# A change to a kernel

A Trainium2 kernel in Tile. Each change is traced through the code before it is run; then its result is given, and at the end why.

## The inputs

From the reference program:

~~~python
D_MODEL = 1024
BATCH = 1
SEQ = 512
DEPTH = 2
HEAD_DIM = 64
NSA_HEADS = 8
NSA_KV_GROUPS = 1
NSA_HPG = NSA_HEADS // NSA_KV_GROUPS
SB_HEADS = 4
SB_HEAD_DIM = 128
ROPE_THETA = 500000.0
ROT_DIM = HEAD_DIM // 4
CMP_BLOCK = 32
CMP_STRIDE = 16
CMP_HIDDEN = 256
SEL_BLOCK = 64
SEL_TOP_N = 8
WINDOW = 512
Q_BLOCK = 128
D_FF = 4 * D_MODEL
RMS_EPS = 1e-6
NSA_W = NSA_HEADS * HEAD_DIM
KV_W = NSA_KV_GROUPS * HEAD_DIM
SB_W = SB_HEADS * SB_HEAD_DIM
IN_W = NSA_W + 6 * KV_W + 3 * NSA_HEADS + 3 * SB_W + 2 * D_MODEL
kernel_name = 'hybrid_nsa_stickbreaking_sqrelu_block'
_drawn_inputs = setup_inputs
def setup_inputs(seed: int = 0) -> dict:
    key = jax.random.key(seed)
    ks = jax.random.split(key, 12)
    f32 = jnp.float32
    def nrm(k, shape, fan_in):
        return jax.random.normal(k, shape, f32) * (fan_in ** -0.5)
    x = jax.random.normal(ks[0], (BATCH, SEQ, D_MODEL), f32)
    positions = jnp.broadcast_to(jnp.arange(SEQ, dtype=jnp.int32)[None, :], (BATCH, SEQ))
    norm_g = 1.0 + 0.05 * jax.random.normal(ks[1], (DEPTH, 4, D_MODEL), f32)
    w_in = nrm(ks[2], (DEPTH, D_MODEL, IN_W), D_MODEL)
    cmp_pe = 0.5 * jax.random.normal(ks[3], (DEPTH, 2, CMP_BLOCK, HEAD_DIM), f32)
    cmp_w1 = nrm(ks[4], (DEPTH, 2, CMP_BLOCK * HEAD_DIM, CMP_HIDDEN), CMP_BLOCK * HEAD_DIM)
    cmp_w2 = nrm(ks[5], (DEPTH, 2, CMP_HIDDEN, HEAD_DIM), CMP_HIDDEN)
    w_nsa_o = nrm(ks[6], (DEPTH, NSA_W, D_MODEL), NSA_W)
    w_sb_o = nrm(ks[7], (DEPTH, SB_W, D_MODEL), SB_W)
    w_out = nrm(ks[8], (DEPTH, D_MODEL, D_MODEL), D_MODEL)
    w_ff1 = nrm(ks[9], (DEPTH, D_MODEL, D_FF), D_MODEL)
    w_ff2 = nrm(ks[10], (DEPTH, D_FF, D_MODEL), D_FF)
    return {'x': x, 'positions': positions, 'norm_g': norm_g, 'w_in': w_in, 'cmp_pe': cmp_pe,
            'cmp_w1': cmp_w1, 'cmp_w2': cmp_w2, 'w_nsa_o': w_nsa_o, 'w_sb_o': w_sb_o,
            'w_out': w_out, 'w_ff1': w_ff1, 'w_ff2': w_ff2}
def setup_inputs(seed=0):
    import zlib
    import numpy as np
    out = dict(_drawn_inputs(seed))
    spreads = {}
    factors = {}
    for name, (base, spread) in spreads.items():
        noise = np.random.default_rng([zlib.crc32(name.encode()), seed]).standard_normal(out[name].shape)
        drawn = base * np.exp(spread * noise) if base else spread * noise
        out[name] = __import__('jax').numpy.asarray(drawn.astype(out[name].dtype))
    for name, factor in factors.items():
        out[name] = (out[name] * factor).astype(out[name].dtype)
    return out
~~~

## The kernel

This version passes the check below. Parts that the changes do not touch are left out, as marked.

~~~python
import numpy as np
from contextlib import ExitStack
import concourse.bass as bass
import concourse.tile as tile
from concourse import mybir
from concourse._compat import with_exitstack
F32 = mybir.dt.float32
F32R = mybir.dt.float32r
I32 = mybir.dt.int32
AF = mybir.ActivationFunctionType
# ... lines 11 to 17 stand in the diff
KT = D // P
DEPTH = 2
EPS = 1e-6
NEG = -1e30
QT = T // P
NC = 31
SHUF = list(range(8, 16)) + list(range(0, 8)) + list(range(16, 32))
C_MASK, C_IDENT, C_CM, C_COL, C_W = 0, 640, 768, 896, 904
# ... lines 26 to 33 left out
def layer_kernel(ctx, tc, xT, pos, gvec, tri, consts, smalls, w_in, w1, w_o, w_out, ff1, ff2, out):
    nc = tc.nc
    V, S, G, E = nc.vector, nc.scalar, nc.gpsimd, nc.tensor
    cp = ctx.enter_context(tc.tile_pool(name="cp", bufs=1))
    sp = ctx.enter_context(tc.tile_pool(name="sp", bufs=1))
    pp = ctx.enter_context(tc.tile_pool(name="pp", bufs=2, space=PSUM))
    dp = ctx.enter_context(tc.tile_pool(name="dp", bufs=1, space=bass.MemoryType.DRAM))
    xsave = dp.tile([P, KT, T], F32, name="xsave")
    BUFS = {"L": 20, "Q": 12, "P": 12, "pt": 4, "t": 4, "f": 4, "sig": 4, "act": 16, "st": 1, "sq": 1, "R": 2}
    def big(tag, name, dt=F32):
        return sp.tile([P, T], dt, tag=tag, bufs=BUFS[tag], name=name)
    def half(name):
        return sp.tile([P, 256], F32, tag="sv", bufs=3, name=name)
    def psum(tag, name):
        return pp.tile([P, T], F32, tag=tag, bufs=2, name=name)
    bank = [0]
    def any_bank(name):
        bank[0] += 1
        return psum(("d", "s", "t", "o")[bank[0] % 4], name)
# ... lines 53 to 58 left out
    mask = cst[:, C_MASK:C_MASK + 640]
    zero = cst[:, C_MASK:C_MASK + 512]
    ident = cst[:, C_IDENT:C_IDENT + P]
    cmask = cst[:, C_CM:C_CM + P].rearrange("p (q c) -> p q c", c=32)
    col = lambda i: cst[:, C_COL + i:C_COL + i + 1]
    invf, sgn, rowvis, one_c = col(0), col(1), col(2), col(3)
# ... lines 65 to 68 left out
    trin = cp.tile([P, P], F32R, name="trin")
    onen = cp.tile([P, P], F32R, name="onen")
    rc = cp.tile([P, P], F32R, name="rc")
# ... lines 72 to 76 left out
        S.activation(trin, tr, AF.Copy, scale=-1.0)
        S.activation(onen, ones, AF.Copy, scale=-1.0)
        S.activation(rc, ones, AF.Copy, scale=0.0)
# ... lines 80 to 92 left out
        S.activation(n, ang, AF.Sin, scale=0.5)
        S.activation(s4, ang, AF.Sin, scale=0.25)
# ... lines 95 to 105 left out
    def gsub(out, a, b):
        G.tensor_tensor(out, a, b, ALU.subtract)
    class Weight:
        def __init__(self, src, tag="w", sub=None):
            raw = sp.tile([P, 1024], F32, tag="wr", bufs=2, name="w_raw")
            nc.sync.dma_start(raw, src)
            if tag == "w":
                h = sp.tile([P, 1024], F32R, tag="wh", bufs=3, name="w_hi")
# ... lines 114 to 123 left out
        def hi(self, k, w=P):
            c = k * w
            return self.h[c // 512][:, c % 512:c % 512 + w]
        def lo(self, k, w=P):
            c = k * w
            return self.l[c // 512][:, c % 512:c % 512 + w]
    def split(hi, lo, src):
        S.activation(hi, src, AF.Copy)
        V.tensor_tensor(lo, src, hi.bitcast(F32), ALU.subtract)
    def three(ps, w, k, act, first, last):
        ah, al = act
        E.matmul(ps, w.hi(k), ah, start=first, stop=False)
        E.matmul(ps, w.hi(k), al, start=False, stop=False)
        return E.matmul(ps, w.lo(k), ah, start=False, stop=last)
    def dense(ps, w, acts, k0=0):
        n = len(acts)
        for k in range(n):
            three(ps, w, k0 + k, acts[k], k == 0, k == n - 1)
    HALVES = (slice(0, 256), slice(256, 512))
# ... lines 143 to 153 stand in the diff
    def rstd_fin(R, acc, c):
        n = c.stop - c.start
        ss = psum("t", "ss")[:, 0:n]
        E.matmul(ss, ones, acc, start=True, stop=True)
        v = half("var")
        y = R[:, c]
        S.activation(y, ss, AF.Ln, scale=1.0 / D, bias=eps_c)
        V.tensor_scalar(v, ss, 1.0 / D, EPS, ALU.mult, ALU.add)
        S.activation(y, y, AF.Exp, scale=-0.5)
        V.tensor_tensor(acc, y, y, ALU.mult)
        V.scalar_tensor_tensor(v, acc, -0.5, v, ALU.mult, ALU.mult)
        V.scalar_tensor_tensor(y, v, 1.5, y, ALU.add, ALU.mult)
    def xsplit(act, xk, g, c):
        h, l = act[0][:, c], act[1][:, c]
        S.activation(h, xk[:, c], AF.Copy, scale=g)
        V.scalar_tensor_tensor(l, xk[:, c], g, h.bitcast(F32), ALU.mult, ALU.subtract)
    def sq_add(acc, src, first, c, eng):
        n = c.stop - c.start
        if first:
            S.activation(acc, src, AF.Square)
        else:
            sq = big("sq", "sq")[:, 0:n]
            S.activation(sq, src, AF.Square)
# ... lines 177 to 212 stand in the diff
                G.tensor_tensor(x[k][:, c], t, xo[k], ALU.add)
                if nxt is not None:
# ... lines 215 to 226 stand in the diff
        V.stream_shuffle(sh, q, SHUF)
        G.tensor_tensor(dst, q, cosT, ALU.mult)
        V.tensor_tensor(sh, sh, sinT, ALU.mult)
        V.tensor_tensor(dst, dst, sh, ALU.add)
    def stack(q, parity, dst):
# ... lines 232 to 235 left out
    class Compress:
        def __init__(self, l, i, R, ps, sml):
# ... lines 238 to 245 left out
            src = kc[:, 0:496].rearrange("p (c k two) -> p k two c", k=8, two=2)
            src2 = kc[:, 16:512].rearrange("p (c k two) -> p k two c", k=8, two=2)
            V.tensor_tensor(blk[:, 0:8, 0:NC], src[:, :, 0, :], pe[:, 0:8, None].to_broadcast([P, 8, NC]), ALU.add)
            V.tensor_tensor(blk[:, 8:16, 0:NC], src2[:, :, 0, :], pe[:, 8:16, None].to_broadcast([P, 8, NC]), ALU.add)
            self.hl = [big("L", f"bhl{i}{j}", F32R).rearrange("p (k s c) -> p k s c", s=2, c=32) for j in range(2)]
            for j in range(2):
# ... lines 252 to 286 stand in the diff
                for j in range(2):
                    E.matmul(po[0:64, 0:32], w2(j), ht[:, 32 * j:32 * j + 32], start=(j == 0), stop=(j == 1))
                S.activation(rc[0:64, 0:32], po[0:64, 0:32], AF.Copy)
                V.tensor_tensor(rc[0:64, 32:64], po[0:64, 0:32], rc[0:64, 0:32].bitcast(F32), ALU.subtract)
                S.activation(rc[64:128, 64:128], rc[0:64, 0:64].bitcast(F32), AF.Copy)
                return rc
            for j in range(2):
                E.matmul(po[0:32, 0:64], ht[:, 32 * j:32 * j + 32], w2(j), start=(j == 0), stop=(j == 1))
            vc = cp.tile([32, P], F32R, tag="vc", bufs=1, name="vc")
# ... lines 296 to 314 stand in the diff
        if l == 0:
            constants(*tab)
# ... lines 317 to 340 stand in the diff
        V.tensor_tensor(gts[0:24], gts[0:24], R[0:24], ALU.mult)
        gate = cp.tile([P, 96], F32, tag="gate", name="gate")
        K1 = [big("L", "K1s", F32R), big("L", "K1w", F32R)]
        K2 = [big("L", "K2s", F32R), big("L", "K2w", F32R)]
        def keys():
# ... lines 346 to 353 left out
        V2 = [big("L", f"V2{b}", F32R).rearrange("p (k s d) -> p k s d", s=2, d=64) for b in range(2)]
        def values():
            pt = psum("t", "v_t")
# ... lines 357 to 359 left out
            for b in range(2):
                S.activation(V2[b][:, :, 0, :], pv[:, :, b, :], AF.Copy)
                V.tensor_tensor(V2[b][:, :, 1, :], pv[:, :, b, :], V2[b][:, :, 0, :].bitcast(F32), ALU.subtract)
            pt = psum("t", "g_t")
            for qt in range(QT):
                E.transpose(pt[:, 24 * qt:24 * qt + 24], gts[0:24, P * qt:P * qt + P], ident[0:24, 0:24])
            S.activation(gate, pt[:, 0:96], AF.Exp, scale=-1.0)
# ... lines 367 to 374 stand in the diff
            rope(qr, q, "f", tab)
            for j in range(2):
                xr = big("L", f"xr{a}{j}", F32R)
                stack(qr, j, xr)
                Xs.append(xr)
            ph, pl = big("P", "qph", F32R), big("P", "qpl", F32R)
            split(ph, pl, q)
            plain.append((ph, pl))
        def scores(a, Sc):
            pc = psum("s", "sc")
            for qt in range(QT):
                for i in range(2):
# ... lines 387 to 411 stand in the diff
            V.tensor_reduce(cm, Sc, AX.X, ALU.max)
            V.tensor_tensor(Sc, Sc, cm[:, :, :, None].to_broadcast(b4), ALU.subtract)
            S.activation(Sc, Sc, AF.Exp, scale=0.125)
            cs = cp.tile([P, QT, 4], F32, tag="cs8", bufs=2, name="cs8")
            V.tensor_reduce(cs, Sc, AX.X, ALU.add)
            V.reciprocal(cs, cs)
# ... lines 418 to 572 stand in the diff
            wo = Weight(w_o[l, m])
            pa = psum("o", "ya")
            dense(pa, wo, o_nsa)
            V.tensor_tensor(sig[0], pa, sig[0], ALU.mult)
            pb = psum("o", "yb")
            dense(pb, wo, o_sb, k0=4)
            V.tensor_tensor(sig[1], pb, sig[1], ALU.mult)
            V.tensor_tensor(sig[0], sig[0], sig[1], ALU.add)
            tg = "Q" if m < 6 else "L"
# ... lines 582 to 589 stand in the diff
            ps = any_bank("wout")
# ... lines 591 to 597 stand in the diff
            hs = []
            def relu2(m, ps):
                r = big("t", "relu")
                V.scalar_tensor_tensor(r, ps, 0.0, R, ALU.max, ALU.mult)
                S.activation(r, r, AF.Square)
                tg = "Q" if m < 6 else "L"
# ... lines 604 to 620 stand in the diff
            for m in range(KT if c < 3 else 5):
                ps = any_bank("ff2")
                dense(ps, Weight(ff2[l, c, m]), hs)
                if c == 0:
                    V.tensor_copy(ffa[m], ps)
                else:
# ... lines 627 to 644 stand in the diff
    c[:, C_MASK + 512:C_MASK + 640] = np.where(p[None, :] <= p[:, None], 0.0, NEG)
    c[:, C_IDENT:C_IDENT + P] = np.eye(P)
    t = np.arange(T).reshape(QT, P)
    cl = 16 * np.arange(32) + 31
    cm = np.where(cl[None, None, :] <= t[:, :, None], 0.0, NEG)
# ... lines 650 to 661 left out
def _layout(x, positions, norm_g, w_in, cmp_pe, cmp_w1, cmp_w2, w_nsa_o, w_sb_o, w_out, w_ff1, w_ff2):
    L = DEPTH
    xT = x[0].T.reshape(KT, P, T).transpose(1, 0, 2)
# ... lines 665 to 667 left out
    ng = w_in[:, :, 896:920].reshape(L, KT, P, 24).transpose(0, 2, 1, 3).reshape(L, P, 192)
    smalls = np.concatenate([pe, w2, ng], axis=2)
    kv = lambda i: np.arange(512 + 64 * i, 576 + 64 * i)
    cols = [np.concatenate([kv(0), kv(1)]), np.concatenate([kv(2), kv(4)]), np.concatenate([kv(3), kv(5)])]
# ... lines 672 to 679 left out
    w1 = cmp_w1.reshape(L, 2, 4, 4, P, 256).transpose(0, 1, 2, 4, 3, 5)
# ... lines 681 to 688 left out
def kernel(**inputs):
# ... lines 690 to 694 left out
    for name, a in host.items():
        arrays[f"in_{name}_dram"] = a
        args.append(nc.dram_tensor(f"in_{name}_dram", a.shape, mybir.dt.from_np(a.dtype), kind="ExternalInput").ap())
    args.append(nc.dram_tensor("out_0_dram", (P, KT, T), F32, kind="ExternalOutput").ap())
# ... lines 699 to 703 left out
~~~

## The check

Each version is built for the chip and then run in the instruction-level simulator with its race detector on. The run must end, and the outputs must be finite and agree with the reference within bounds. A version can fail by a data race, a semaphore race, a deadlock, NaN or inf, wrong values, a read of memory that it has not written, or a refusal by the build. The simulator fills memory that was never written with NaN and refuses most reads of bytes that still belong to an earlier tile. Tile gives a tile its slot at its first write; tiles of one tag take their slots in the order in which the code first writes them, while other ready work may be reordered; a deadlock over slots is found when the kernel is built. The race detector takes semaphore waits and drains, with what follows from them, as order. Queue order serves between TensorE's matmuls and transposes, except in the row-tile case below; on another engine it does not order a compute instruction's write after an earlier compute instruction's read, whatever the distance. It also counts as data races, when nothing orders them, two engines on one PSUM bank and 32-partition quadrant, reads included; two matmuls from different row tiles of one tiling mode into one bank and quadrant; and two Pool instructions in which different Q7 cores both read or both write the same 16 partitions, the cores being counted from each operand's start partition. A wait on an engine's compute instruction covers its earlier compute instructions. Most reads of SBUF or PSUM bytes last written under another tensor's name are refused, padding included.

## Change 1, to the kernel above

~~~diff
--- before.py
+++ after.py
@@ -11,7 +11,9 @@
 ALU = mybir.AluOpType
 AX = mybir.AxisListType
 PSUM = bass.MemoryType.PSUM
-PRIO = 2000
+LEAD = 2
+FILL_NSA = 4
+FILL_SB = (3, 3)
 P = 128
 T = 512
 D = 1024
@@ -143,11 +145,10 @@
     FULL = (slice(0, 512),)
     def cols(acts, c):
         return [(h[:, c], l[:, c]) for h, l in acts]
-    def dense_head(group, acts, halves):
-        for c in halves:
-            for k in range(KT):
-                for ps, w in group:
-                    three(ps[:, c], w, k, (acts[k][0][:, c], acts[k][1][:, c]), k == 0, k == KT - 1)
+    def head_step(group, acts, c, ks):
+        for k in ks:
+            for ps, w in group:
+                three(ps[:, c], w, k, (acts[k][0][:, c], acts[k][1][:, c]), k == 0, k == KT - 1)
     def gcol(l, n, k):
         c = (l * 4 + n) * KT + k
         return gv[:, c:c + 1]
@@ -177,36 +178,35 @@
             eng.tensor_tensor(acc, acc, sq, ALU.add)
     def new_acts():
         return [(big("act", f"ah{k}", F32R), big("act", f"al{k}", F32R)) for k in range(KT)]
-    def tail(l, n, mixed, acc, psrc, group, acts, prev, src, nxt):
+    def tail(l, n, mixed, acc, load, acts, prev, src, nxt, head):
+        group = (5, 6, 7)
         na = new_acts() if nxt is not None else None
-        ws = {}
-        pst = {}
         R = big("R", "Rpost")
         R2 = big("R", "Rpre") if nxt is not None else None
-        for hf, c in enumerate(HALVES):
-            xo = []
-            if src is not None:
-                for j in range(4):
-                    t = big("sig", "x_old").rearrange("p (a t) -> p a t", a=2)
-                    nc.sync.dma_start(t, src[:, 2 * j:2 * j + 2, c])
-                    xo += [t[:, 0, :], t[:, 1, :]]
-                if hf == 0:
-                    for k in range(KT):
-                        x[k] = big("L", f"x{k}")
+        ws = [load(m) for m in group]
+        pst = [psum("s" if m == 7 else "o", f"tail{m}") for m in group]
+        def products(hf, i):
+            c = HALVES[hf]
+            dense(pst[i][:, c], ws[i], cols(acts, c))
+        def evacuate(hf, i):
+            c = HALVES[hf]
+            m, ps = group[i], pst[i][:, c]
+            if prev is None:
+                V.tensor_copy(mixed[m][:, c], ps)
             else:
-                xo = [x[k][:, c] for k in range(KT)]
-            for m in group:
-                if hf == 0:
-                    ws[m] = psrc(m)
-                    pst[m] = psum("o" if m != group[-1] else "s", f"tail{m}")
-                ps = pst[m][:, c]
-                dense(ps, ws[m], cols(acts, c))
-                if prev is None:
-                    V.tensor_copy(mixed[m][:, c], ps)
-                else:
-                    V.tensor_tensor(mixed[m][:, c], ps, prev[m][:, c], ALU.add)
-                sq_add(acc[:, c], mixed[m][:, c], False, c, V)
-            rstd_fin(R, acc[:, c], c)
+                V.tensor_tensor(mixed[m][:, c], ps, prev[m][:, c], ALU.add)
+            sq_add(acc[:, c], mixed[m][:, c], False, c, V)
+        def old(hf):
+            if src is None:
+                return [x[k][:, HALVES[hf]] for k in range(KT)]
+            r = []
+            for j in range(4):
+                t = big("sig", "x_old").rearrange("p (a t) -> p a t", a=2)
+                nc.sync.dma_start(t, src[:, 2 * j:2 * j + 2, HALVES[hf]])
+                r += [t[:, 0, :], t[:, 1, :]]
+            return r
+        def residual(hf, xo):
+            c = HALVES[hf]
             for k in range(KT):
                 t = big("t", "pn")[:, 0:256]
                 V.scalar_tensor_tensor(t, mixed[k][:, c], gcol(l, n, k), R[:, c], ALU.mult, ALU.mult)
@@ -215,12 +215,42 @@
                     xsplit(na[k], x[k], gcol(nxt[0], nxt[1], k), c)
                 else:
                     nc.sync.dma_start(out[:, k, c], x[k][:, c])
-            if nxt is not None:
-                acc2 = half("acc2")
-                for k in range(KT):
-                    sq_add(acc2, x[k][:, c], k == 0, c, V)
-                rstd_fin(R2, acc2, c)
-        return na, R2
+        def squares(hf):
+            c = HALVES[hf]
+            acc2 = half("acc2")
+            for k in range(KT):
+                sq_add(acc2, x[k][:, c], k == 0, c, V)
+            return acc2
+        for i in range(3):
+            products(0, i)
+            evacuate(0, i)
+        xo = old(0)
+        if src is not None:
+            for k in range(KT):
+                x[k] = big("L", f"x{k}")
+        products(1, 0)
+        rstd_fin(R, acc[:, HALVES[0]], HALVES[0])
+        evacuate(1, 0)
+        hd = head() if nxt is not None else None
+        residual(0, xo)
+        for i in (1, 2):
+            products(1, i)
+            evacuate(1, i)
+        xo = old(1)
+        if nxt is None:
+            rstd_fin(R, acc[:, HALVES[1]], HALVES[1])
+            residual(1, xo)
+            return None
+        head_step(hd, na, HALVES[0], (0, 1))
+        rstd_fin(R, acc[:, HALVES[1]], HALVES[1])
+        residual(1, xo)
+        a2 = squares(0)
+        head_step(hd, na, HALVES[0], range(2, KT))
+        head_step(hd, na, HALVES[1], (0, 1, 2))
+        rstd_fin(R2, a2, HALVES[0])
+        a2 = squares(1)
+        head_step(hd, na, HALVES[1], range(3, KT))
+        return na, R2, hd, lambda: rstd_fin(R2, a2, HALVES[1])
     def rope(dst, q, tag, tab):
         cosT, sinT = tab
         sh = big(tag, "rope_sh")
@@ -252,35 +282,36 @@
                 b = blk[:, 8 * j:8 * j + 8, :]
                 S.activation(self.hl[j][:, :, 0, :], b, AF.Copy)
                 V.tensor_tensor(self.hl[j][:, :, 1, :], b, self.hl[j][:, :, 0, :].bitcast(F32), ALU.subtract)
-            self.ph = None
-        def step(self, us):
-            if self.ph is None:
-                self.ph = psum("s", "cmp_h")[0:64, 0:256]
-            for u in us:
-                w = Weight(w1[self.l, self.i, u], sub=V if u % 2 else None)
-                for kk in range(4):
-                    k = u * 4 + kk
-                    lhs = self.hl[k // 8][:, k % 8, :, :].rearrange("p s c -> p (s c)")
-                    E.matmul(self.ph, lhs, w.hi(kk, 256), start=(k == 0), stop=False)
-                    E.matmul(self.ph, lhs, w.lo(kk, 256), start=False, stop=(k == 15))
-        def finish(self):
-            l, i, ph = self.l, self.i, self.ph
-            hs = big("t", "cmp_hs")[0:32, 0:256]
-            S.activation(hs, ph[32:64], AF.Copy)
-            V.tensor_tensor(hs, ph[0:32], hs, ALU.add)
-            u3 = big("t", "cmp_u3")[0:32, 0:256]
-            S.activation(u3, hs, AF.Square)
+            self.ph = psum("s", "cmp_h")[0:64, 0:256]
+        def load(self, u):
+            self.w = Weight(w1[self.l, self.i, u], sub=V if u % 2 else None)
+        def step(self, u):
+            for kk in range(4):
+                k = u * 4 + kk
+                lhs = self.hl[k // 8][:, k % 8, :, :].rearrange("p s c -> p (s c)")
+                E.matmul(self.ph, lhs, self.w.hi(kk, 256), start=(k == 0), stop=False)
+                E.matmul(self.ph, lhs, self.w.lo(kk, 256), start=False, stop=(k == 15))
+            if u == 3:
+                self.hs = big("t", "cmp_hs")[0:64, 0:256]
+                S.activation(self.hs, self.ph, AF.Copy)
+        def gelu(self):
+            pt = psum("t", "cmp_t")
+            for j in range(2):
+                E.transpose(pt[:, 64 * j:64 * j + 64], self.hs[:, P * j:P * j + P], ident[0:64, 0:64])
+            ht = cp.tile([P, 64], F32, tag="cmt", bufs=2, name="cmp_ht")
+            u3 = cp.tile([P, 64], F32, tag="cmu", bufs=1, name="cmp_u3")
+            V.tensor_reduce(ht.rearrange("p (j c) -> p j c", j=2), pt[:, 0:128].rearrange("p (j s c) -> p j c s", j=2, s=2),
+                            AX.X, ALU.add)
+            S.activation(u3, ht, AF.Square)
             V.tensor_scalar(u3, u3, 0.044715, 1.0, ALU.mult, ALU.add)
-            V.tensor_tensor(u3, u3, hs, ALU.mult)
+            V.tensor_tensor(u3, u3, ht, ALU.mult)
             S.activation(u3, u3, AF.Exp, scale=-2.0 * 0.7978845608028654)
             V.tensor_scalar(u3, u3, 1.0, None, ALU.add)
             V.reciprocal(u3, u3)
-            V.tensor_tensor(hs, hs, u3, ALU.mult)
-            pt = psum("t", "cmp_t")
-            for j in range(2):
-                E.transpose(pt[:, 32 * j:32 * j + 32], hs[:, P * j:P * j + P], ident[0:32, 0:32])
-            ht = cp.tile([P, 64], F32, tag="cmt", bufs=2, name="cmp_ht")
-            V.tensor_copy(ht, pt[:, 0:64])
+            V.tensor_tensor(ht, ht, u3, ALU.mult)
+            self.ht = ht
+        def finish(self):
+            i, ht = self.i, self.ht
             po = psum("t", "cmp_o")
             w2 = lambda j: self.sml[:, S_W2 + i * 128 + 64 * j:S_W2 + i * 128 + 64 * j + 64]
             if i == 0:
@@ -296,19 +327,53 @@
             S.activation(vc[:, 0:64], po[0:32, 0:64], AF.Copy)
             V.tensor_tensor(vc[:, 64:128], po[0:32, 0:64], vc[:, 0:64].bitcast(F32), ALU.subtract)
             return vc
-    def layer(l, acts, R):
-        def unit(u, tag="w"):
-            return Weight(w_in[l, u], tag)
-        def proj(u):
+    class Filler:
+        def __init__(self):
+            self.gens, self.late, self.n = [], [], 0
+        def add(self, gen):
+            self.gens.append(gen)
+        def run(self, n):
+            while n > 0 and self.gens:
+                try:
+                    next(self.gens[0])
+                    n -= 1
+                    self.n += 1
+                except StopIteration:
+                    self.gens.pop(0)
+                while self.late and self.late[0][0] <= self.n:
+                    self.late.pop(0)[1]()
+        def later(self, n, fn):
+            self.late.append((self.n + n, fn))
+        def until(self, done):
+            while not done():
+                if self.gens:
+                    self.run(1)
+                else:
+                    self.late.pop(0)[1]()
+    def head_in(l):
+        return lambda: [(psum(tg, f"head{u}"), Weight(w_in[l, u], wt))
+                        for u, (tg, wt) in enumerate((("d", "P"), ("d", "P"), ("t", "w")))]
+    def head_ff(l):
+        return lambda: [(psum(tg, f"ffh{m}"), Weight(ff1[l, m], wt))
+                        for m, (tg, wt) in enumerate((("d", "P"), ("d", "P"), ("t", "w")))]
+    def layer(l, acts, R, heads, fin):
+        fill = Filler()
+        def product(u, done):
             ps = psum("d", f"proj{u}")
-            dense(ps, unit(u), acts)
-            return ps
-        if l == 0:
-            for c in HALVES:
-                acc = half("acc0")
-                for k in range(KT):
-                    sq_add(acc, x[k][:, c], k == 0, c, V)
-                rstd_fin(R, acc, c)
+            w = Weight(w_in[l, u])
+            for k in range(KT):
+                ah, al = acts[k]
+                E.matmul(ps, w.hi(k), ah, start=(k == 0), stop=False)
+                yield
+                E.matmul(ps, w.hi(k), al, start=False, stop=False)
+                yield
+                E.matmul(ps, w.lo(k), ah, start=False, stop=(k == KT - 1))
+                if k == KT - 1:
+                    done(ps)
+                yield
+        def run(gen, n=24):
+            for _ in range(n):
+                next(gen)
         sml = big("pt", "sml")
         nc.sync.dma_start(sml[:, 0:S_W], smalls[l])
         tab = big("sig", "cosT"), big("sig", "sinT")
@@ -317,24 +382,24 @@
         else:
             for i in range(2):
                 nc.sync.dma_start(tab[i], rsave[:, i, :])
-        heads = [(psum(tg, f"head{u}"), unit(u, wt)) for u, (tg, wt) in enumerate((("d", "P"), ("d", "P"), ("o", "w")))]
-        dense_head(heads, acts, FULL if l == 0 else HALVES)
-        kk, vv = big("t", "kk"), big("t", "vv")
-        V.tensor_tensor(kk, heads[1][0], R, ALU.mult)
-        V.tensor_tensor(vv, heads[2][0], R, ALU.mult)
-        ck = Compress(l, 0, R, heads[0][0], sml)
-        cv = Compress(l, 1, R, heads[0][0], sml)
         gw = sml[:, S_NG:S_NG + 192].rearrange("p (k c) -> p k c", c=24)
         gwt = big("pt", "gw", F32R).rearrange("p (k s c) -> p k s c", s=2, c=32)
         S.activation(gwt[:, :, 0, 0:24], gw, AF.Copy)
         V.tensor_tensor(gwt[:, :, 1, 0:24], gw, gwt[:, :, 0, 0:24].bitcast(F32), ALU.subtract)
         V.tensor_scalar(gwt[:, :, :, 24:32], zero.rearrange("p (k s c) -> p k s c", s=2, c=32)[:, :, :, 24:32], 0.0, None,
                         ALU.mult)
-        pg = psum("d", "ng")
+        pg = psum("o", "ng")
         for k in range(KT):
             lhs = gwt[:, k, :, :].rearrange("p s c -> p (s c)")
             E.matmul(pg[0:64], lhs, acts[k][0], start=(k == 0), stop=False)
             E.matmul(pg[0:64], lhs, acts[k][1], start=False, stop=(k == KT - 1))
+            if k == 4:
+                fin()
+        ck = Compress(l, 0, R, heads[0][0], sml)
+        kk, vv = big("t", "kk"), big("t", "vv")
+        V.tensor_tensor(kk, heads[1][0], R, ALU.mult)
+        V.tensor_tensor(vv, heads[2][0], R, ALU.mult)
+        cv = Compress(l, 1, R, heads[0][0], sml)
         gts = big("pt", "gts")
         S.activation(gts[0:24], pg[32:56], AF.Copy)
         V.tensor_tensor(gts[0:24], pg[0:24], gts[0:24], ALU.add)
@@ -367,8 +432,8 @@
             V.tensor_scalar(gate, gate, 1.0, None, ALU.add)
             V.reciprocal(gate, gate)
         Xs, plain = [], []
-        def queries(a):
-            ps = proj(3 + a)
+        def queries(ps):
+            a = len(plain)
             q = big("f", "q")
             V.tensor_tensor(q, ps, R, ALU.mult)
             qr = big("f", "qr")
@@ -387,25 +452,38 @@
                     E.matmul(pc[:, P * qt:P * qt + P], plain[a][i][:, P * qt:P * qt + P], rc, start=(i == 0), stop=(i == 1))
             o = 2 * (a % 2)
             V.tensor_reduce(Sc[:, :, o:o + 2, :], pc.rearrange("p (q h s c) -> p q h c s", q=QT, h=2, s=2), AX.X, ALU.add)
+        q = product(3, queries)
+        run(q, 6)
         keys()
-        queries(0)
-        ck.step((0, 1))
+        for u in range(4):
+            ck.load(u)
+            run(q, 6 if u < 2 else 3)
+            ck.step(u)
         values()
-        ck.step((2, 3))
-        queries(1)
-        rc = ck.finish()
-        cv.step((0, 1))
-        queries(2)
-        cv.step((2, 3))
+        q = product(4, queries)
+        run(q, 6)
+        for u in range(4):
+            cv.load(u)
+            run(q, 4)
+            cv.step(u)
+            if u == 1:
+                ck.gelu()
+        run(q, 2)
+        ck.finish()
+        q = product(5, queries)
+        run(q, 12)
+        cv.gelu()
+        run(q, 12)
         vc = cv.finish()
-        queries(3)
-        Scs = []
-        for g in range(2):
-            Scs.append(cp.tile([P, QT, 4, 32], F32, tag="Sc", bufs=2, name="Sc"))
-            scores(2 * g, Scs[g])
-            scores(2 * g + 1, Scs[g])
+        Scs = [cp.tile([P, QT, 4, 32], F32, tag="Sc", bufs=2, name="Sc") for _ in range(2)]
+        scores(0, Scs[0])
+        q = product(6, queries)
+        run(q, 8)
+        scores(1, Scs[0])
+        run(q, 16)
         gate = gate.rearrange("p (q h b) -> p q h b", q=QT, h=8)
-        def cmp_softmax(g, Sc):
+        def cmp_softmax(g):
+            Sc = Scs[g]
             b4 = [P, QT, 4, 32]
             V.tensor_tensor(Sc, Sc, cmask[:, :, None, :].to_broadcast(b4), ALU.add)
             cm = cp.tile([P, QT, 4], F32, tag="cm8", bufs=2, name="cm8")
@@ -418,155 +496,236 @@
             V.tensor_tensor(cs, cs, gate[:, :, 4 * g:4 * g + 4, 0], ALU.mult)
             V.tensor_scalar(cs[:, 0, :], cs[:, 0, :], rowvis, None, ALU.mult)
             V.tensor_tensor(Sc, Sc, cs[:, :, :, None].to_broadcast(b4), ALU.mult)
-        def attend(g, X, Sc):
-            o = [(big("L", f"onh{p}", F32R), big("L", f"onl{p}", F32R)) for p in range(2)]
-            for qt in range(QT):
-                n = (qt + 1) * P
-                qs = slice(qt * P, qt * P + P)
-                po = psum("o", "o_nsa")
-                for b in range(2):
-                    mx = cp.tile([P, 4], F32, tag="mx", bufs=4, name="mx")
-                    sm4 = cp.tile([P, 4], F32, tag="sm4", bufs=4, name="sm4")
-                    pr = []
-                    for h in range(4):
-                        s = psum("s", "s")
-                        E.matmul(s[:, :n], X[h][:, qs], K1[b][:, :n], start=True, stop=False)
-                        E.matmul(s[:, :n], X[h][:, qs], K2[b][:, :n], start=False, stop=True)
-                        pb = big("P", "P")
-                        V.tensor_tensor_reduce(pb[:, :n], s[:, :n], mask[:, 640 - n:640], 1.0, -3e38, ALU.add, ALU.max,
-                                               accum_out=mx[:, h:h + 1])
-                        pr.append(pb)
-                    V.tensor_scalar(mx, mx, -0.125, None, ALU.mult)
-                    for h in range(4):
-                        S.activation(pr[h][:, :n], pr[h][:, :n], AF.Exp, scale=0.125, bias=mx[:, h:h + 1],
-                                     accum_out=sm4[:, h:h + 1])
-                    V.reciprocal(sm4, sm4)
-                    V.tensor_tensor(sm4, sm4, gate[:, qt, 4 * g:4 * g + 4, 1 + b], ALU.mult)
-                    for h in range(4):
-                        if qt < 9:
-                            V.tensor_scalar(pr[h][:, :n], pr[h][:, :n], sm4[:, h:h + 1], None, ALU.mult)
-                        else:
-                            G.tensor_tensor(pr[h][:, :n], pr[h][:, :n], sm4[:, h:h + 1].to_broadcast([P, n]), ALU.mult)
-                    for kt in range(qt + 1):
-                        pt = psum("t", "p_t")
-                        for h in range(4):
-                            E.transpose(pt[:, P * h:P * h + P], pr[h][:, P * kt:P * kt + P], ident)
-                        ph, pl = big("pt", "pth", F32R), big("pt", "ptl", F32R)
-                        split(ph, pl, pt)
-                        v = V2[b][:, kt, :, :].rearrange("p s d -> p (s d)")
-                        E.matmul(po, v, ph, start=(b == 0 and kt == 0), stop=False)
-                        E.matmul(po, v, pl, start=False, stop=False)
-                pt = psum("t", "pc_t")
-                for h in range(4):
-                    E.transpose(pt[0:32, P * h:P * h + P], Sc[:, qt, h, :], ident)
-                ph, pl = big("pt", "pch", F32R), big("pt", "pcl", F32R)
-                split(ph[0:32], pl[0:32], pt[0:32])
-                E.matmul(po, vc, ph[0:32], start=False, stop=False)
-                E.matmul(po, vc, pl[0:32], start=False, stop=True)
-                lo = big("t", "o_lo")
-                S.activation(lo[0:64], po[64:128], AF.Copy)
-                of = big("t", "o_f")
-                ov = of[:, 0:256].rearrange("p (a q) -> p a q", a=2)
-                pov = po.rearrange("p (a j q) -> p a j q", a=2, j=2)
-                lov = lo.rearrange("p (a j q) -> p a j q", a=2, j=2)
-                for j in range(2):
-                    V.tensor_tensor(ov[64 * j:64 * j + 64], pov[0:64, :, j, :], lov[0:64, :, j, :], ALU.add)
-                for a in range(2):
-                    split(o[a][0][:, qs], o[a][1][:, qs], ov[:, a, :])
-            return o
+        sb_in = {}
         def sb_project(h):
             qkv = []
-            for i in range(3):
-                ps = proj(7 + 3 * h + i)
+            def take(ps):
+                i = len(qkv)
                 th, tl = big("Q", f"sb{i}h", F32R), big("Q", f"sb{i}l", F32R)
                 f = big("f", "sbf")
+                qkv.append((th, tl))
                 if i == 0:
                     V.scalar_tensor_tensor(f, ps, 128.0 ** -0.5, R, ALU.mult, ALU.mult)
                 else:
                     V.tensor_tensor(f, ps, R, ALU.mult)
-                if i == 2:
+                if i < 2:
+                    S.activation(th, f, AF.Copy)
+                    gsub(tl, f, th.bitcast(F32))
+                    return
+                def turn():
                     pt = psum("d", "sbv_t")
                     for kt in range(QT):
                         E.transpose(pt[:, P * kt:P * kt + P], f[:, P * kt:P * kt + P], ident)
                     split(th, tl, pt)
-                else:
-                    S.activation(th, f, AF.Copy)
-                    gsub(tl, f, th.bitcast(F32))
-                qkv.append((th, tl))
-            return qkv
-        def sb_attend(h, qkv):
-            (qh, ql), (kh, kl), (vh, vl) = qkv
-            sps, zs = {}, {}
-            tg = "P" if h % 2 == 0 else "L"
-            shi = [big(tg, f"sph{j}", F32R) for j in range(3)]
-            slo = [big(tg, f"spl{j}", F32R) for j in range(3)]
-            loc = {0: (0, 0), 1: (1, 0), 3: (1, 384), 2: (2, 0)}
-            for kb in (3, 2, 1, 0):
-                q0 = kb * P
-                n = T - q0
-                ks = slice(q0, q0 + P)
-                z = psum("s" if kb % 2 else "t", "z")
-                zs[kb] = z
-                E.matmul(z[:, :n], kh[:, ks], qh[:, q0:], start=True, stop=False)
-                E.matmul(z[:, :n], kh[:, ks], ql[:, q0:], start=False, stop=False)
-                E.matmul(z[:, :n], kl[:, ks], qh[:, q0:], start=False, stop=True)
-                e = big("t", "sbe")
-                S.activation(e[:, :n], z[:, :n], AF.Abs)
-                S.activation(e[:, :n], e[:, :n], AF.Exp, scale=-1.0)
-                S.activation(e[:, :n], e[:, :n], AF.Ln, bias=one_c)
-                V.scalar_tensor_tensor(e[:, :n], z[:, :n], 0.0, e[:, :n], ALU.max, ALU.add)
-                G.affine_select(e[:, :P], e[:, :P], [[1, P]], ALU.is_gt, 0.0, base=0, channel_multiplier=-1)
-                j, off = loc[kb]
-                hi, lo = shi[j][:, off:off + n], slo[j][:, off:off + n]
-                split(hi, lo, e[:, :n])
-                sps[kb] = (hi, lo)
-                E.matmul(z[:, :n], trin, hi, start=False, stop=False, skip_group_check=True)
-                E.matmul(z[:, :n], trin, lo, start=False, stop=(kb == 3), skip_group_check=True)
-                for kb2 in range(kb + 1, 4):
-                    o2 = (kb2 - kb) * P
-                    for w, i in enumerate(sps[kb2]):
-                        E.matmul(z[:, o2:n], onen, i, start=False, stop=(kb2 == 3 and w == 1), skip_group_check=True)
-            po = psum("o", "o_sb")
-            for kb in (3, 2, 1, 0):
-                q0 = kb * P
-                n = T - q0
-                ks = slice(q0, q0 + P)
-                a = big("t", "sba")
-                last_exp = S.activation(a[:, :n], zs[kb][:, :n], AF.Exp)
-                G.affine_select(a[:, :P], a[:, :P], [[1, P]], ALU.is_gt, 0.0, base=0, channel_multiplier=-1)
-                ah, al = big("pt", "sah", F32R), big("pt", "sal", F32R)
-                V.tensor_copy(ah[:, :n], a[:, :n])
-                V.tensor_tensor(al[:, :n], a[:, :n], ah[:, :n].bitcast(F32), ALU.subtract)
-                E.matmul(po[:, q0:], vh[:, ks], ah[:, :n], start=(kb == 3), stop=False, skip_group_check=True)
-                E.matmul(po[:, q0:], vh[:, ks], al[:, :n], start=False, stop=False, skip_group_check=True)
-                E.matmul(po[:, q0:], vl[:, ks], ah[:, :n], start=False, stop=(kb == 0), skip_group_check=True)
-            oh, ol = big("L", f"osh{h}", F32R), big("L", f"osl{h}", F32R)
-            split(oh, ol, po)
-            return (oh, ol), last_exp
+                    sb_in[h] = qkv
+                fill.later(8, turn)
+            for i in range(3):
+                fill.add(product(7 + 3 * h + i, take))
+        sigs = {}
         def gate_project(m):
-            sig = []
-            for i in range(2):
-                ps = proj(19 + 2 * m + i)
+            s2 = []
+            def take(ps):
                 s = big("sig", "sig")
                 V.tensor_tensor(s, ps, R, ALU.mult)
-                sig.append(s)
-            return sig
-        sb_in = {0: sb_project(0), 1: sb_project(1)}
-        sigs = {0: gate_project(0), 1: gate_project(1)}
+                s2.append(s)
+                sigs[m] = s2
+            for i in range(2):
+                fill.add(product(19 + 2 * m + i, take))
+        sb_project(0)
+        sb_project(1)
+        gate_project(0)
+        groups = [(g, qt, b) for g in range(2) for qt in range(QT) for b in range(2)]
+        pend = {}
+        def nsa_scores(j, heads):
+            g, qt, b = groups[j]
+            n = (qt + 1) * P
+            qs = slice(qt * P, qt * P + P)
+            if 0 in heads:
+                mx = cp.tile([P, 4], F32, tag="mx", bufs=4, name="mx")
+                sm4 = cp.tile([P, 4], F32, tag="sm4", bufs=4, name="sm4")
+                pend[j] = ([], mx, sm4)
+            pr, mx, sm4 = pend[j]
+            for h in heads:
+                s = psum("s", "s")
+                X = Xs[4 * g + h]
+                E.matmul(s[:, :n], X[:, qs], K1[b][:, :n], start=True, stop=False)
+                E.matmul(s[:, :n], X[:, qs], K2[b][:, :n], start=False, stop=True)
+                pb = big("P", "P")
+                V.tensor_tensor_reduce(pb[:, :n], s[:, :n], mask[:, 640 - n:640], 1.0, -3e38, ALU.add, ALU.max,
+                                       accum_out=mx[:, h:h + 1])
+                pr.append(pb)
+            if 3 in heads:
+                V.tensor_scalar(mx, mx, -0.125, None, ALU.mult)
+                for h in range(4):
+                    S.activation(pr[h][:, :n], pr[h][:, :n], AF.Exp, scale=0.125, bias=mx[:, h:h + 1],
+                                 accum_out=sm4[:, h:h + 1])
+                V.reciprocal(sm4, sm4)
+                V.tensor_tensor(sm4, sm4, gate[:, qt, 4 * g:4 * g + 4, 1 + b], ALU.mult)
+                for h in (3, 0, 1, 2):
+                    if h == 3 and qt >= 2:
+                        G.tensor_tensor(pr[h][:, :n], pr[h][:, :n], sm4[:, h:h + 1].to_broadcast([P, n]), ALU.mult)
+                    else:
+                        V.tensor_scalar(pr[h][:, :n], pr[h][:, :n], sm4[:, h:h + 1], None, ALU.mult)
+        items = []
+        for j, (g, qt, b) in enumerate(groups):
+            items += [(j, kt) for kt in range(qt + 1)]
+            if b == 1:
+                items.append((j, "c"))
+        banks, probs = {}, {}
+        def nsa_turn(it):
+            j, kt = it
+            g, qt, b = groups[j]
+            pt = psum("t", "p_t")
+            ph, pl = big("pt", "pth", F32R), big("pt", "ptl", F32R)
+            if kt == "c":
+                for h in range(4):
+                    E.transpose(pt[0:32, P * h:P * h + P], Scs[g][:, qt, h, :], ident)
+                split(ph[0:32], pl[0:32], pt[0:32])
+            else:
+                for h in (0, 1, 2, 3):
+                    E.transpose(pt[:, P * h:P * h + P], pend[j][0][h][:, P * kt:P * kt + P], ident)
+                split(ph, pl, pt)
+            probs[it] = (ph, pl)
         o_nsa = []
-        with tc.high_priority(offset=PRIO):
-            for g in range(2):
-                cmp_softmax(g, Scs[g])
-                o_nsa += attend(g, Xs[4 * g:4 * g + 4], Scs[g])
+        def nsa_values(it):
+            j, kt = it
+            g, qt, b = groups[j]
+            ph, pl = probs.pop(it)
+            if b == 0 and kt == 0:
+                banks[g, qt] = psum("o", "o_nsa")
+            po = banks[g, qt]
+            if kt != "c":
+                v = V2[b][:, kt, :, :].rearrange("p s d -> p (s d)")
+                E.matmul(po, v, ph, start=(b == 0 and kt == 0), stop=False)
+                E.matmul(po, v, pl, start=False, stop=False)
+                return
+            E.matmul(po, vc, ph[0:32], start=False, stop=False)
+            E.matmul(po, vc, pl[0:32], start=False, stop=True)
+            if qt == 0:
+                o_nsa.extend((big("L", f"onh{p}", F32R), big("L", f"onl{p}", F32R)) for p in range(2))
+            qs = slice(qt * P, qt * P + P)
+            lo, of = big("t", "o_lo"), big("t", "o_f")
+            S.activation(lo[0:64], po[64:128], AF.Copy)
+            ov = of[:, 0:256].rearrange("p (a q) -> p a q", a=2)
+            pov = po.rearrange("p (a j q) -> p a j q", a=2, j=2)
+            lov = lo.rearrange("p (a j q) -> p a j q", a=2, j=2)
+            for i in range(2):
+                V.tensor_tensor(ov[64 * i:64 * i + 64], pov[0:64, :, i, :], lov[0:64, :, i, :], ALU.add)
+            for a in range(2):
+                h, lw = o_nsa[2 * g + a]
+                split(h[:, qs], lw[:, qs], ov[:, a, :])
+        nsa_scores(0, (0, 1))
+        fill.run(6)
+        nsa_scores(0, (2, 3))
+        scores(2, Scs[1])
+        fill.run(6)
+        nsa_scores(1, (0, 1))
+        scores(3, Scs[1])
+        fill.run(6)
+        nsa_scores(1, (2, 3))
+        fill.run(6)
+        cmp_softmax(0)
+        def turn(i):
+            nsa_turn(items[i])
+            j, kt = items[i]
+            if kt != "c" and j + 2 < len(groups):
+                c = groups[j][1] + 1
+                hs = tuple(range(4 * kt // c, 4 * (kt + 1) // c))
+                if hs:
+                    nsa_scores(j + 2, hs)
+            if (j, kt) == (5, 0):
+                cmp_softmax(1)
+        for i in range(LEAD):
+            turn(i)
+            fill.run(4)
+        for i, (j, kt) in enumerate(items):
+            if i + LEAD < len(items):
+                turn(i + LEAD)
+            fill.run(FILL_NSA)
+            nsa_values((j, kt))
+        fill.until(lambda: 0 in sb_in)
+        gate_project(1)
+        blocks = [(h, kb) for h in range(4) for kb in (3, 2, 1, 0)]
+        zs, sps, spt, accs, aps = {}, {}, {}, {}, {}
+        loc = {0: (0, 0), 1: (1, 0), 3: (1, 384), 2: (2, 0)}
+        def sb_scores(i):
+            h, kb = blocks[i]
+            fill.until(lambda: h in sb_in)
+            (qh, ql), (kh, kl), _ = sb_in[h]
+            q0 = kb * P
+            n = T - q0
+            ks = slice(q0, q0 + P)
+            z = psum("s" if i % 2 else "t", "z")
+            zs[i] = z
+            E.matmul(z[:, :n], kh[:, ks], qh[:, q0:], start=True, stop=False)
+            E.matmul(z[:, :n], kh[:, ks], ql[:, q0:], start=False, stop=False)
+            E.matmul(z[:, :n], kl[:, ks], qh[:, q0:], start=False, stop=True)
+            e = big("t", "sbe")
+            S.activation(e[:, :n], z[:, :n], AF.Abs)
+            S.activation(e[:, :n], e[:, :n], AF.Exp, scale=-1.0)
+            S.activation(e[:, :n], e[:, :n], AF.Ln, bias=one_c)
+            V.scalar_tensor_tensor(e[:, :n], z[:, :n], 0.0, e[:, :n], ALU.max, ALU.add)
+            G.affine_select(e[:, :P], e[:, :P], [[1, P]], ALU.is_gt, 0.0, base=0, channel_multiplier=-1)
+            j, off = loc[kb]
+            if kb != 1:
+                spt[h, j] = big("P", f"sph{j}", F32R), big("P", f"spl{j}", F32R)
+            hi, lo = spt[h, j][0][:, off:off + n], spt[h, j][1][:, off:off + n]
+            split(hi, lo, e[:, :n])
+            sps[h, kb] = (hi, lo)
+        def sb_sums(i):
+            h, kb = blocks[i]
+            n = T - kb * P
+            z = zs[i]
+            for k2 in range(3, kb, -1):
+                o2 = (k2 - kb) * P
+                for s in sps[h, k2]:
+                    E.matmul(z[:, o2:n], onen, s, start=False, stop=False, skip_group_check=True)
+            hi, lo = sps[h, kb]
+            E.matmul(z[:, :n], trin, hi, start=False, stop=False, skip_group_check=True)
+            E.matmul(z[:, :n], trin, lo, start=False, stop=True, skip_group_check=True)
+            a = big("t", "sba")
+            ex = S.activation(a[:, :n], z[:, :n], AF.Exp)
+            G.affine_select(a[:, :P], a[:, :P], [[1, P]], ALU.is_gt, 0.0, base=0, channel_multiplier=-1)
+            ah, al = big("pt", "sah", F32R), big("pt", "sal", F32R)
+            V.tensor_copy(ah[:, :n], a[:, :n])
+            V.tensor_tensor(al[:, :n], a[:, :n], ah[:, :n].bitcast(F32), ALU.subtract)
+            aps[i] = (ah, al)
+            return ex
         o_sb = []
-        for h in range(4):
-            oh, last_exp = sb_attend(h, sb_in[h])
-            o_sb.append(oh)
-            if h < 2:
-                sb_in[h + 2] = sb_project(h + 2)
+        def sb_values(i):
+            h, kb = blocks[i]
+            vh, vl = sb_in[h][2]
+            q0 = kb * P
+            n = T - q0
+            ks = slice(q0, q0 + P)
+            if kb == 3:
+                accs[h] = psum("o", "o_sb")
+            po = accs[h]
+            ah, al = aps.pop(i)
+            E.matmul(po[:, q0:], vh[:, ks], ah[:, :n], start=(kb == 3), stop=False, skip_group_check=True)
+            E.matmul(po[:, q0:], vh[:, ks], al[:, :n], start=False, stop=False, skip_group_check=True)
+            E.matmul(po[:, q0:], vl[:, ks], ah[:, :n], start=False, stop=(kb == 0), skip_group_check=True)
+            if kb == 0:
+                oh, ol = big("L", f"osh{h}", F32R), big("L", f"osl{h}", F32R)
+                split(oh, ol, po)
+                o_sb.append((oh, ol))
+                if h < 2:
+                    sb_project(h + 2)
+        n = len(blocks)
+        last_exp = None
+        for i in range(n + 3):
+            if i < n:
+                sb_scores(i)
+            fill.run(FILL_SB[0])
+            if 2 <= i < n + 2:
+                last_exp = sb_sums(i - 2)
+            fill.run(FILL_SB[1])
+            if i >= 3:
+                sb_values(i - 3)
+        fill.until(lambda: not fill.gens and not fill.late)
         merged = []
         for m in range(KT):
-            sig = sigs.pop(m) if m in sigs else gate_project(m)
+            sig = sigs.pop(m)
             with tc.issue_after(last_exp.ins):
                 for s in sig:
                     S.activation(s, s, AF.Sigmoid)
@@ -582,8 +741,10 @@
             mh, ml = big(tg, f"mh{m}", F32R), big(tg, f"ml{m}", F32R)
             split(mh, ml, sig[0])
             merged.append((mh, ml))
+            if m + 2 < KT:
+                gate_project(m + 2)
+                fill.run(48)
         exp_table()
-        TG = [5, 6, 7]
         mixed = [big("L", f"mix{m}") for m in range(KT)]
         acc = big("st", "macc")
         for m in range(5):
@@ -591,7 +752,8 @@
             dense(ps, Weight(w_out[l, m]), merged)
             S.activation(mixed[m], ps, AF.Copy)
             sq_add(acc, mixed[m], m == 0, FULL[0], V)
-        acts, R = tail(l, 1, mixed, acc, lambda m: Weight(w_out[l, m]), TG, merged, None, xT if l == 0 else xsave, (l, 2))
+        acts, R, hd, fin = tail(l, 1, mixed, acc, lambda m: Weight(w_out[l, m]), merged, None, xT if l == 0 else xsave,
+                                (l, 2), head_ff(l))
         ffa = [big("L", f"ffa{m}") for m in range(KT)]
         acc = None
         for c in range(4):
@@ -604,17 +766,13 @@
                 hh, hl = big(tg, f"hh{m}", F32R), big(tg, f"hl{m}", F32R)
                 split(hh, hl, r)
                 hs.append((hh, hl))
-            m0 = 0
-            if c == 0:
-                hd = [(psum(tg, f"ffh{m}"), Weight(ff1[l, m], wt))
-                      for m, (tg, wt) in enumerate((("d", "P"), ("d", "P"), ("t", "w")))]
-                dense_head(hd, acts, HALVES)
-                for m in range(3):
-                    relu2(m, hd[m][0])
-                m0 = 3
-            for m in range(m0, KT):
+            for m in range(3 if c == 0 else 0, KT):
                 ps = any_bank("ff1")
                 dense(ps, Weight(ff1[l, c * KT + m]), acts)
+                if c == 0 and m == 3:
+                    fin()
+                    for i in range(3):
+                        relu2(i, hd[i][0])
                 relu2(m, ps)
             if c == 3:
                 acc = big("st", "facc")
@@ -627,18 +785,30 @@
                     V.tensor_tensor(ffa[m], ps, ffa[m], ALU.add)
                 if c == 3:
                     sq_add(acc, ffa[m], m == 0, FULL[0], V)
-        acts, R = tail(l, 3, ffa, acc, lambda m: Weight(ff2[l, 3, m]), TG, hs, ffa, None,
-                       (l + 1, 0) if l + 1 < DEPTH else None)
-        if l + 1 < DEPTH:
+        last = l + 1 == DEPTH
+        r = tail(l, 3, ffa, acc, lambda m: Weight(ff2[l, 3, m]), hs, ffa, None, None if last else (l + 1, 0),
+                 None if last else head_in(l + 1))
+        if not last:
             for k in range(KT):
                 nc.sync.dma_start(xsave[:, k, :], x[k])
-        return acts, R
-    acts = new_acts()
-    for k in range(KT):
-        xsplit(acts[k], x[k], gcol(0, 0, k), FULL[0])
-    R = big("R", "R0")
-    for l in range(DEPTH):
-        acts, R = layer(l, acts, R)
+        return r
+    with tc.manual_schedule(engines={mybir.EngineType.PE}):
+        acts = new_acts()
+        for k in range(KT):
+            xsplit(acts[k], x[k], gcol(0, 0, k), FULL[0])
+        R = big("R", "R0")
+        accs = []
+        for c in HALVES:
+            a = half("acc0")
+            for k in range(KT):
+                sq_add(a, x[k][:, c], k == 0, c, V)
+            accs.append(a)
+        hd = head_in(0)()
+        head_step(hd, acts, FULL[0], range(KT))
+        rstd_fin(R, accs[0], HALVES[0])
+        nxt = acts, R, hd, lambda: rstd_fin(R, accs[1], HALVES[1])
+        for l in range(DEPTH):
+            nxt = layer(l, *nxt)
 def _consts():
     c = np.zeros((P, C_W), np.float32)
     p = np.arange(P)
~~~

### Trace

1. The hunks, in order.
 - Constants: `PRIO` goes; `LEAD = 2`, `FILL_NSA = 4`, `FILL_SB` come.
 - `dense_head` becomes `head_step(group, acts, c, ks)`, the same products in pieces.
 - `tail` is cut into products, evacuate, residual and squares. It loads the next head (PSUM "d", "d", "t") inside itself and returns `hd` and a deferred `rstd_fin`.
 - `Compress`: load, step, gelu and finish are separate; the gelu runs transposed, in `cp` tiles.
 - `Filler`, `head_in`, `head_ff`: generators of PE products on PSUM "d".
 - `layer` start: "ng" moves to PSUM "o", with `fin()` inside it at `k == 4`.
 - NSA and stick-breaking become look-ahead pipelines over tags "P", "pt", "t", "s", "o".
 - Merge: gate projections come through the filler.
 - FF: `relu2` of the three head banks and `fin()` now come after the dense product of `m == 3`.
 - Top level: `manual_schedule` for PE, so TensorE follows the code's order.

2. Rule for the slots. A first write needs a slot, tiles of one tag are first written in code order, and PE instructions stay in code order. A cycle arises if every slot of the tag is released only by work that depends on the waiting write.

3. `head_step` and layer 0's start. "d" holds head0 and head1; "t" holds head2 and then "ss". `fin()` takes "t" again: head2 keeps one slot, the first "ss" is dead after the DVE and ACT reads, so the second is available. The same call in layer 1 has the same two tenants. "ng" sits in "o", so `fin()` in the middle of its accumulation touches another bank.

4. Tag "sv", 3 slots: two `acc0` and one "var". In `tail`, `a2` is rebound by `squares(1)`, and the lambda reads the second value, which is the one wanted. At most two tiles live plus one "var".

5. `tail` weights. `ws = [load(m) for m in group]` holds three "w" weights against `wh` bufs=3. `head()` is called after `products(1, 0)`, the last use of `ws[0]`, so its "w" weight has a slot. The two "P" weights take four tiles each, judged by `self.h[c // 512]` with a lo twin: 8 of 12. PSUM there: "o" 2, "s" 1, "d" 2, "t" 1 plus one "ss". It fits.

6. Compress. `hs` is [64,256]; two transposes write `pt[:, 64j:64j+64]` with `ident[0:64, 0:64]`. The reduce view "p (j s c) -> p j c s" adds columns c and 32+c, the hi and lo parts. `finish` reads `ht[:, 32j:32j+32]`, consistent. `rc` is now the outer tile since `layer` no longer assigns it, and `finish` writes that tile before `scores(0, ...)`.

7. NSA tag "pt", 4 slots. `turn(0)` and `turn(1)` take two pairs; the loop's `turn(2)` comes before `nsa_values(items[0])`. Is that a third pair with no slot? Only `split` (ACT and DVE) waits for it. The PE transposes of turn 2 go to PSUM "t", whose earlier banks were drained by splits 0 and 1. PE then reaches `nsa_values` of item 0, which frees a pair. The split is not on PE and other ready work may pass it, so no cycle.

8. NSA tag "P". In the middle, groups j and j+1 hold 8, and j+2 grows to 4 by the last kt: 12 of 12, and group j is last read there. The head split for qt=3 is one head per kt. At the start `plain` still holds 4 while group 0 takes 4, and this falls as `scores(2)` and `scores(3)` run.

9. Stick-breaking. z(i) and z(i+2) share a tag; `sb_sums(i-2)` runs after `sb_scores(i)`, so two live: fits. `spt` is 6 tiles per head, two heads 12. `aps`: i-2 and i-3, two pairs, 4 of 4. `sb_in` takes 12 of "Q", and heads 2 and 3 are added only after a head's last `sb_values`.

10. Gates: `gate_project(m + 2)` then `fill.run(48)` is two products of 24 yields, so `sigs.pop(m)` finds both entries.

11. FF of layer 0. After `tail(l, 1, ...)`, `hd` = ffh0 and ffh1 in "d" and ffh2 in "t", none evacuated. The code then does, for c == 0, m == 3:
`ps = any_bank("ff1")`, `dense(ps, ...)`, `fin()`, `relu2(i, hd[i][0])` for three i, `relu2(m, ps)`.
Which tag does `any_bank` give? It increments first and indexes ("d","s","t","o"). The w_out loop `for m in range(5)` calls it five times, giving 1 "s", 2 "t", 3 "o", 4 "d", 5 "s". The sixth call is this one: 6 % 4 = 2, so "t".

12. Is a "t" slot then free for `fin()`? Tag "t" has `bufs=2`. Slot one: ffh2, whose last reader is `relu2(2, hd[2][0])`. Slot two: ff1 of m=3, whose last reader is `relu2(3, ps)`. The earlier "ss" banks are dead, and ff1 takes the remaining slot before the new "ss", as code order demands. `fin()` is `rstd_fin(R2, a2, HALVES[1])`, which opens with `ss = psum("t", "ss")` and a matmul into it. It needs a third "t" slot.

13. Can either tenant leave first? `relu2` reads `R` over all 512 columns: `V.scalar_tensor_tensor(r, ps, 0.0, R, ALU.max, ALU.mult)`. This `R` is `R2` from `tail`, and its columns 256 to 511 are written only in this `fin()`, from `ss`. So `ss` waits for ffh2 or ff1 to be released, both wait for `relu2`, `relu2` waits for `R`, and `R` waits for `ss`. No reordering on ACT or DVE opens it, since each edge is data or a slot. In the old order the relus of the three head banks came before m=3 and `R` was complete in `tail`, so nothing of the kind stood there.

14. Layer 1, for comparison: layer 0 makes 5 + 29 + 29 = 63 calls, five more give 68, and m=3 takes 69 % 4 = 1, "s". Free there; the fault is in layer 0 alone. Calls of `any_bank` in left-out lines would shift the count. The visible callers are only w_out, ff1 and ff2; the other printed code names its tags outright.

15. Weighing. The pipelines of NSA and stick-breaking fit their tags, the "pt" one only because its waiters are off PE. The "t" tag at layer 0's FF head does not fit: three tenants, two slots, in a closed cycle that holds on every schedule. Slots are assigned at build, so it would show there as a deadlock, before any simulated value.

Verdict before the run: it deadlocks (chance of passing: 10 in 100).

### Result

The version deadlocked.

~~~text
DeadlockException: Deadlock detected!
Tile ss_4561 (needed by I-4562, InstMatmult from kernel.py::158) is waiting for a slot of tag 't' of pool 'pp' (bufs=2); all of that tag's slots are held by ff1_4530, ffh2_4163.
Tile w_hi_4715 (needed by I-4717, InstActivation from kernel.py::117) is waiting for a slot of tag 'wh' of pool 'sp' (bufs=3); all of that tag's slots are held by w_hi_4601, w_hi_4639, w_hi_4677.
Tile w_raw_4783 (needed by I-4784, InstDMACopy from kernel.py::113) is waiting for a slot of tag 'wr' of pool 'sp' (bufs=2); all of that tag's slots are held by w_raw_4713, w_raw_4751.
If the tiles on a line above must be live at the same time, raise bufs= for their tag or give some of them another tag.
  line 869, in kernel: with tile.TileContext(nc, schedule_with_timeline_sim=True) as tc:
~~~

## Trying a fix

Steps 11 to 13 already found it. `ss_4561` is the bank that `fin()` opens, `ff1_4530` is the product of `m == 3`, and `ffh2_4163` is the third head bank: three tenants, `bufs=2`. The lines on `wh` and `wr` are weights queued behind the stalled TensorE order. The repair tried keeps that product out of "t".

~~~diff
--- before.py
+++ after.py
@@ -768,5 +768,5 @@
                 hs.append((hh, hl))
             for m in range(3 if c == 0 else 0, KT):
-                ps = any_bank("ff1")
+                ps = psum("s", "ff1") if c == 0 and m == 3 else any_bank("ff1")
                 dense(ps, Weight(ff1[l, c * KT + m]), acts)
                 if c == 0 and m == 3:
~~~

With the product in "s", whose earlier tenants `tail7` and w_out are drained without `fin()`, `ss` finds the second "t" slot. The rotation shifts: in layer 0 `m == 4` takes "t", in layer 1 "d", both after `fin()` and the head relus, so their slots come free. Three weights fit `wh` again. The main risk is that everything after this point, and every simulated value, has not yet been checked. Chance of passing: 77 in 100.

The patched version passed the check.

The patch cures the fault for the check: the build orders every tile, and the simulated run, races and values included, passes; the patched version was not run on a chip. It keeps `fin()` behind the product of `m == 3`, so the intended order survives. It gives up the rotation for that one product, in both layers, and shifts the later `any_bank` calls. By the same count, putting `fin()` before that product would also leave `ss` a slot, at the cost of that order; it was not run.

## Why change 1 failed

The rule comes from the check's text: tiles of one tag are first written in code order, and a first write waits for a slot. A bank whose reader needs the result of a later bank of its tag must leave that one a slot.

In the first kernel `tail` completed `R`, and the three head relus stood before `m == 3`, so each bank could be drained whatever tag the counter gave.

On a chip. The build stops while the instructions are being ordered, so no program exists and nothing reaches a chip.

The trace in hindsight. Steps 11 to 13 decided it: the bank count, the two tenants of "t", and the cycle through `R`.

One line of step 1 is false, without effect on the verdict: `head_in` and `head_ff` are not generators on "d" but return functions that open banks in "d", "d" and "t". The generator on "d" is `product`, and `Filler` runs it.

Step 14's count holds for the printed callers. It left calls in left-out lines open, and for layer 0 the message fits there being none before `m == 3`. The pass of the patched version settles that the slot budgets of steps 3 to 10 cause no deadlock.

To carry over. When a reduction that takes a PSUM slot is moved behind products whose evacuation needs its result, count the tenants of its tag at that point, running any rotating bank counter by hand to the exact call.
